# A change to a kernel

A Trainium2 kernel in raw Bass for eight cores. Each change is traced through the code before it is run; then its result is given, and at the end why.

## The inputs

From the reference program:

~~~python
D_MODEL = 1024
BATCH = 8
SEQ = 2048
DEPTH = 2
DEC_BATCH = 128
DEC_SEQ = 8
PAST_LEN = 16384
PAGE_SIZE = 128
H_A = 4
DV_A = D_MODEL // 2 // H_A
DK_A = DV_A // 2
GLA_LOWRANK = 16
GLA_TAU = 16.0
H_B = 4
DV_B = D_MODEL // 2 // H_B
DK_B = 128
H_C = 4
DK_C = D_MODEL // H_C
DV_C = 2 * DK_C
D_FF = ((8 * D_MODEL // 3 + 127) // 128) * 128
CHUNK = 64
ROPE_BASE = 10000.0
EPS = 1e-6
N_EVEN = (DEPTH + 1) // 2
N_ODD = DEPTH // 2
EVEN_SPLITS = (H_A * DK_A, H_A * DK_A, H_A * DV_A, H_A * DV_A, GLA_LOWRANK, H_B * DK_B, H_B * DK_B, H_B * DV_B, H_B * DV_B)
EVEN_IN = sum(EVEN_SPLITS)
ODD_SPLITS = (H_C * DK_C, H_C * DK_C, H_C * DV_C, H_C * DV_C)
ODD_IN = sum(ODD_SPLITS)
kernel_name = 'hybrid_gla_hgrn2_retnet_macaron_decode_step'
def setup_inputs(seed: int = 0) -> dict:
    key = jax.random.key(seed)
    ks = jax.random.split(key, 20)
    def nrm(k, shape, scale):
        return jax.random.normal(k, shape, jnp.float32) * scale
    return {
        'x_prompt': nrm(ks[0], (BATCH, SEQ, D_MODEL), 1.0),
        'x_sample': nrm(ks[1], (DEC_BATCH, DEC_SEQ, D_MODEL), 1.0),
        'state_gla': nrm(ks[2], (N_EVEN, DEC_BATCH, H_A, DK_A, DV_A), 0.5),
        'state_hgrn': nrm(ks[3], (N_EVEN, DEC_BATCH, H_B, DK_B, DV_B), 0.5),
        'state_ret': nrm(ks[4], (N_ODD, DEC_BATCH, H_C, DK_C, DV_C), 0.5),
        'norm_w': 1.0 + nrm(ks[5], (DEPTH, 6, D_MODEL), 0.05),
        'ffn_w_gate': nrm(ks[6], (DEPTH, 2, D_MODEL, D_FF), D_MODEL ** -0.5),
        'ffn_w_up': nrm(ks[7], (DEPTH, 2, D_MODEL, D_FF), D_MODEL ** -0.5),
        'ffn_w_down': nrm(ks[8], (DEPTH, 2, D_FF, D_MODEL), D_FF ** -0.5),
        'even_w_in': nrm(ks[9], (N_EVEN, D_MODEL, EVEN_IN), D_MODEL ** -0.5),
        'gla_w_gate2': nrm(ks[10], (N_EVEN, GLA_LOWRANK, H_A * DK_A), GLA_LOWRANK ** -0.5),
        'gla_b_gate': nrm(ks[11], (N_EVEN, H_A * DK_A), 0.1),
        'gla_norm_w': 1.0 + nrm(ks[12], (N_EVEN, DV_A), 0.05),
        'hgrn_lb_table': nrm(ks[13], (DEPTH + 1, H_B * DK_B), 0.5),
        'hgrn_norm_w': 1.0 + nrm(ks[14], (N_EVEN, DV_B), 0.05),
        'even_w_out': nrm(ks[15], (N_EVEN, H_A * DV_A + H_B * DV_B, D_MODEL), (H_A * DV_A + H_B * DV_B) ** -0.5),
        'odd_w_in': nrm(ks[16], (N_ODD, D_MODEL, ODD_IN), D_MODEL ** -0.5),
        'ret_norm_w': 1.0 + nrm(ks[17], (N_ODD, DV_C), 0.05),
        'odd_w_out': nrm(ks[18], (N_ODD, H_C * DV_C, D_MODEL), (H_C * DV_C) ** -0.5),
    }
~~~

## The kernel

This version passes the check below. Parts that the changes do not touch are left out, as marked.

~~~python
import numpy as np
import concourse.bass as bass
import concourse.mybir as mybir
from concourse.bass_utils import run_bass_kernel_spmd
F32, BF16 = mybir.dt.float32, mybir.dt.bfloat16
AF = mybir.ActivationFunctionType
ALU = mybir.AluOpType
D = 1024
NTOK = 2176
DFF = 2816
PAST = 16384
EPS = 1e-6
NCORE = 8
GAMMA = [1.0 - 2.0 ** (-5.0 - h) for h in range(4)]
BLOCKS = [[[0, 1, 2], [3, 4, 16]], [[5, 6, 7], [8, 9, 10]], [[11, 12, 13], [14, 15]]]
NB = 384
SAMPLE = 16
NWS = 10
NWD = 8
LAG = 7
NS0 = 3
def block_of(g, t):
    return 0 if t in BLOCKS[g][0] else 1
def cols_of(g, t):
    i = BLOCKS[g][block_of(g, t)].index(t)
    return slice(i * 128, (i + 1) * 128)
def width(g, b):
    return 128 * len(BLOCKS[g][b])
def late_width(g, b):
    return 128 * (len(BLOCKS[g][b]) + (g == 2) - (g == 0)) if b else width(g, b)
def width_at(g, b, l, late):
    return late_width(g, b) if l and late else width(g, b)
def tiles_of(g):
    return BLOCKS[g][0] + BLOCKS[g][1]
def norm_before(g, l, i):
    if i > 0:
        return (g, l, i - 1)
    return (g, 0, 5) if l else None
def weave(mains, steps):
    steps = list(steps)
    for m in mains:
        yield m
        if steps:
            yield from steps.pop(0)
    for s in steps:
        yield from s
MAINS = ("er", "ev", "eqb", "eq", "ek", "eg", "ox", "og", "ov")
def make_order():
    order = []
    add = order.append
    def squares(g, l, i, b, kc):
        return ("sq", g, l, i, b, kc)
    def apply(g, l, i, b, kcs):
        return [("ap", g, l, i, b, kc) for kc in kcs]
    def pre_norm(g, l, i, b):
        return [[("st", g, l, i, b)], apply(g, l, i, b, range(4)), apply(g, l, i, b, range(4, 8))]
    def norms(g, l, i, b):
        steps = [[("st", g, l, i, b)]]
        if (l, i) == (1, 5):
            steps += [apply(g, l, i, b, range(4)), apply(g, l, i, b, range(4, 8)) + [("yout", g, b)]]
            if g < 2:
                steps += [[("xin", g + 1, b)], [squares(g + 1, 0, 0, b, kc) for kc in range(8)]] + pre_norm(g + 1, 0, 0, b)
            return steps
        nxt = (g, 1, 0) if i == 5 else (g, l, i + 1)
        for k0 in range(0, 8, 2):
            steps.append([x for kc in (k0, k0 + 1) for x in (("ap", g, l, i, b, kc), squares(*nxt, b, kc))])
        return steps + pre_norm(*nxt, b)
    def ffn(g, l, f, steps, lag=LAG):
        def gu(j, b):
            return ("gu", g, l, f, j, b)
        def dn(m, b):
            return [("dn", g, l, f, m, b), squares(g, l, 4 * f + 1, b, m)]
        order.extend(weave([gu(j, 0) for j in range(lag)], steps))
        for j in range(lag, 22):
            order.extend([gu(j, 0), gu(j - lag, 1)])
        for m in range(8):
            order.extend(dn(m, 0))
            if m < lag:
                add(gu(22 - lag + m, 1))
        chain = norms(g, l, 4 * f + 1, 0)
        for m in range(8):
            order.extend(dn(m, 1))
            if chain:
                order.extend(chain.pop(0))
        for c in chain:
            order.extend(c)
        return norms(g, l, 4 * f + 1, 1)
    def outproj(g, l, steps=()):
        order.extend(x for y in weave([[("op", g, l, m, 0), squares(g, l, 3, 0, m)] for m in range(8)], [[s] for s in steps]) for x in y)
        chain = norms(g, l, 3, 0)
        for m in range(8):
            order.extend([("op", g, l, m, 1), squares(g, l, 3, 1, m)])
            if chain:
                order.extend(chain.pop(0))
        for c in chain:
            order.extend(c)
        return norms(g, l, 3, 1)
    def gla_proj(g, b):
        tiles = BLOCKS[g][b]
        values = [[("ev", g, 0, t)] for t in tiles]
        values[-2].append(("eg", g, 0, 0, b))
        values[-1].append(("eg", g, 0, 1, b))
        gates = [[("er", g, h, b)] for h in range(4)]
        gates[0].append(("et", g, 0, 0, b))
        gates[1].append(("et", g, 0, 1, b))
        return [[("elr", g, b)]] + values + gates + [[(k, g, c, b)] for c in range(2) for k in ("eq", "ek")]
    def hgrn_proj(g, b):
        mains = [[("eg", g, 1, c, b)] for c in range(4)] + [[("ev", g, 1, t)] for t in BLOCKS[g][b]]
        mains += [[("eqb", g, c, b)] for c in range(4)] + [[("er", g, h, b)] for h in range(4, 8)]
        for c in range(4):
            mains[c + 1].append(("ef", g, c, b))
            mains[c + 2].append(("et", g, 1, c, b))
            mains[c + 3].append(("ey", g, c, b))
            mains[max(c + 4, len(mains) - 6 + c)].append(("em", g, c, b))
        return mains
# ... lines 116 to 134 left out
        units = [[("sload", g, p)]] + [[("os", g, p, j, v)] for j in range(16) for v in range(2)]
# ... lines 136 to 145 left out
    def even(g, steps):
        before, seq = steps, []
        for b in range(2):
            for mx, proj in enumerate((gla_proj, hgrn_proj)):
                seq.extend(x for y in weave(proj(g, b), [[c] for c in before]) for x in y)
                before = even_attn(g, mx, b)
        order.extend(with_states(g, 0, seq))
        return before
    def odd_proj(g, h, b):
        return ([[("ox", g, h, 0, 0, b)], [("ox", g, h, 0, 1, b), ("orot", g, h, 0, b)],
                 [("ox", g, h, 1, 0, b)], [("ox", g, h, 1, 1, b), ("orot", g, h, 1, b)]]
                + [[("ov", g, h, t)] for t in BLOCKS[g][b]] + [[("og", g, h, d, b)] for d in range(4)])
# ... lines 158 to 173 left out
    def odd(g, steps):
        add(("orope", g))
        before, seq = steps, []
        for h in range(4):
            seq.append(("odq", g, h))
            for b in range(2):
                seq.extend(x for y in weave(odd_proj(g, h, b), [[c] for c in before]) for x in y)
                if g == 0 and h == 0 and b == 0:
                    seq.append(("xpark", g))
                before = odd_attn(g, h, b)
        order.extend(with_states(g, 1, seq))
        return before
# ... lines 186 to 188 left out
    order.extend(squares(0, 0, 0, 0, kc) for kc in range(8))
# ... lines 190 to 229 left out
def wd_of(u):
    return ("dn",) + u[1:5] if u[0] == "dn" else None
class Plan:
    RINGS = {"A": (0, 1), "B": (2, 3), "C": (4, 5), "F": (0, 1, 2), "f": (0, 1)}
    @staticmethod
    def rings(u):
        if u[0] == "gu":
            return "AB"
        if u[0] == "dn":
            return "C"
        if u[0] in ("er", "elr", "eg", "eqb", "eq", "ek", "ev", "og", "ox", "ov", "op"):
            return "f" if u[1] == 0 and (u[0][0] == "e" or u[:3] == ("op", 0, 0)) else "F"
        return ""
# ... lines 243 to 257 left out
class Sig:
    def __init__(self, nc, name, known, step):
        self.sem, self.known, self.step, self.n, self.at = nc.alloc_semaphore(name), known, step, 0, {}
    def tick(self, key):
        self.n += self.step
        self.at[key] = self.n
        return self.sem, self.step
    def value(self, key):
        return self.known[key] if self.known is not None else self.step
class Eng:
    def __init__(self, e):
        self.e, self.seen = e, {}
    def wait_ge(self, sig, key):
        v = sig.value(key)
        if self.seen.get(sig, 0) < v:
            self.seen[sig] = v
            self.e.wait_ge(sig.sem, v)
def _consts():
# ... lines 276 to 278 left out
    pos = np.concatenate([np.arange(2048), np.tile(PAST + np.arange(8), 16)]).astype(np.float32)
# ... lines 280 to 311 left out
CONST_SHAPES = dict(ident=[128, 128], ones=[128, 128], rope=[128, 2, NTOK], mask0=[128, 2, 128],
                    scanm=[128, 2, NB], epsr=[3, 4, 2, 128], dmt=[128, 4, 2, 128], dkc=[128, 4, 2], bm=[128, 16],
                    hm=[128, 2])
IN_SHAPES = dict(
# ... lines 316 to 320 left out
OUT_SHAPES = dict(yT=[D, NTOK], gla_p=[4, 64, 128], hgrn_p=[4, 128, 128], ret_p=[4, 256, 512],
                  gla_s=[16, 4, 64, 128], hgrn_s=[16, 4, 128, 128], ret_s=[16, 4, 256, 512])
def build(known=None):
    nc = bass.Bass("TRN2", target_bir_lowering=False)
    P = Plan()
    dr = {}
    for k, shp in IN_SHAPES.items():
        dr[k] = nc.dram_tensor(k, shp, F32, kind="ExternalInput").ap()
    for k, shp in CONST_SHAPES.items():
        dr[k] = nc.dram_tensor("c_" + k, shp, F32, kind="ExternalInput").ap()
    for k, shp in OUT_SHAPES.items():
        dr[k] = nc.dram_tensor(k, shp, F32, kind="ExternalOutput").ap()
    scr_ret = nc.dram_tensor("scr_ret", [4, 256, 512], F32, kind="Internal").ap()
    pk_x = nc.dram_tensor("pk_x", [128, 8, 128], F32, kind="Internal").ap()
    pk_q = nc.dram_tensor("pk_q", [4, 128, 2, 128], BF16, kind="Internal").ap()
    pk_v = nc.dram_tensor("pk_v", [4, 128, 512], BF16, kind="Internal").ap()
    pk_k = nc.dram_tensor("pk_k", [4, 128, 256], BF16, kind="Internal").ap()
    pk_g = nc.dram_tensor("pk_g", [4, 128, 4, 128], BF16, kind="Internal").ap()
    pk_o = nc.dram_tensor("pk_o", [4, 128, 512], F32, kind="Internal").ap()
    pk_h = nc.dram_tensor("pk_h", [2, 128, 4, 128], BF16, kind="Internal").ap()
    def sb(name, shape, dt):
        return nc.alloc_sbuf_tensor(name, shape, dt)
    X = [sb("X%d" % b, [128, 8, NB], F32) for b in range(2)]
    XN = [sb("XN%d" % b, [128, 8, NB], BF16) for b in range(2)]
    HB = [sb("HB%d" % b, [128, 22, NB], BF16) for b in range(2)]
    YB = [sb("YB%d" % b, [128, 8, NB], F32) for b in range(2)]
    flat = [y[:, :, :].rearrange("p a n -> p (a n)") for y in YB]
    FB, FG, TQ = ([flat[0][:, i * NB:(i + 1) * NB] for i in r] for r in ((0, 1), (2, 3), (4, 5, 6, 7)))
    FG.append(flat[1][:, 1024:1024 + NB])
    ZE = [flat[1][:, i * 512:(i + 1) * 512] for i in range(2)]
    WDR = sb("WDR", [128, NWD * 22 * 128], BF16)
    WD = [WDR[:, i * 2816:(i + 1) * 2816].rearrange("p (a n) -> p a n", a=22) for i in range(NWD)]
    QE = [WDR[:, i * 1536:(i + 1) * 1536].rearrange("p (a n) -> p a n", a=4) for i in (0, 1)]
    KE = [WDR[:, i * 1536:(i + 1) * 1536].rearrange("p (a n) -> p a n", a=4) for i in (2, 3)]
    VE = [WDR[:, i * 1536:(i + 1) * 1536].rearrange("p (a n) -> p a n", a=3) for i in (4, 5)]
    KT = [WDR[:, i * 1536:(i + 1) * 1536].rearrange("p (a n) -> p a n", a=3) for i in (6, 7)]
    SE = WDR[:, 13824:14848].bitcast(F32).rearrange("p (a n) -> p a n", a=4)
    TK = [WDR[:, 12288 + i * 768:12288 + (i + 1) * 768].bitcast(F32) for i in range(2)]
    SSQ = WDR[:, 15360:15616].rearrange("p (a n) -> p a n", a=2)
    SSV, SSK = WDR[:, 15616:16128], WDR[:, 16128:16384]
    S0F = [WDR[:, 16384 + i * 2048:18432 + i * 2048].bitcast(F32).rearrange("p (a n) -> p a n", a=2) for i in range(NS0)]
    ROPE = [WDR[:, b * 1536:(b + 1) * 1536].bitcast(F32).rearrange("p (a n) -> p a n", a=2) for b in range(2)]
    QK = [WDR[:, 3072 + b * 1536:4608 + b * 1536].rearrange("p (a n) -> p a n", a=4) for b in range(2)]
    VR = [WDR[:, 6144 + b * 1536:7680 + b * 1536].rearrange("p (a n) -> p a n", a=3) for b in range(2)]
    SR = [WDR[:, 9216 + i * 2048:11264 + i * 2048].bitcast(F32).rearrange("p (a n) -> p a n", a=2) for i in range(2)]
    SRB = [WDR[:, 13312 + i * 1024:14336 + i * 1024].rearrange("p (a n) -> p a n", a=2) for i in range(2)]
    QKF = flat[0][:, 0:4 * NB].rearrange("p (a n) -> p a n", a=4)
    QKC = flat[0][:, 4 * NB:6 * NB].rearrange("p (a n) -> p a n", a=2)
    QKS = flat[0][:, 6 * NB:8 * NB].rearrange("p (a n) -> p a n", a=2)
    ZR = [flat[1][:, b * 4 * NB:(b + 1) * 4 * NB].rearrange("p (a n) -> p a n", a=4) for b in range(2)]
    spare = [x[:, 16:22, :].rearrange("p a n -> p (a n)") for x in HB]
    SQ, VX = spare[0][:, 0:512], [spare[0][:, 512 + 512 * i:1024 + 512 * i] for i in range(2)]
    KX = [spare[0][:, 512 + 256 * i:768 + 256 * i] for i in range(2)]
    GS = spare[0][:, 1024:1536].rearrange("p (a n) -> p a n", a=4)
    KR = spare[0][:, 1536:2304].rearrange("p (a n) -> p a n", a=3)
    S0B = [spare[1][:, 1024 * i:1024 * i + 1024].rearrange("p (a n) -> p a n", a=2) for i in range(2)]
    LR = [spare[0][0:16, 1536 + NB * b:1536 + NB * (b + 1)] for b in range(2)]
    RS = [sb("RS%d" % b, [128, NB], F32) for b in range(2)]
    TMP = [sb("TMP%d" % i, [128, NB], F32) for i in range(2)]
    SGR = sb("SGR", [128, 2 * NB], F32)
    SGT = [SGR[:, i * NB:(i + 1) * NB] for i in range(2)]
    OS = SGR[:, 0:512]
    PT = [sb("PT%d" % i, [128, 512], BF16) for i in range(2)]
    RTN = sb("RTN", [128, 1024], F32)
    RT = [RTN[:, 0:512], RTN[:, 512:1024]]
    RTR = [RTN[:, b * NB:(b + 1) * NB] for b in range(2)]
    BC = [sb("BC%d" % i, [128, 3, 4], F32) for i in range(2)]
    EL = [sb("EL%d" % i, [128, 4, 16], F32) for i in range(2)]
    NOML = sb("NOML", [128, 4], F32)
    RTS = sb("RTS", [128, 128], F32)
    ST = [sb("SA", [128, 2, 128], F32), sb("SB", [128, 4, 128], F32)]
    STB = [[sb("SAb%d" % i, [128, 2, 128], BF16) for i in range(2)], [sb("SBb%d" % i, [128, 4, 128], BF16) for i in range(2)]]
    WSR = sb("WSR", [128, 2 * NWS, 8, 128], BF16)
    WS = [WSR[:, 2 * i:2 * i + 2, :, :] for i in range(NWS)]
    IDENT = sb("IDENT", [128, 128], BF16)
    ONES = sb("ONES", [128, 128], BF16)
    MASK0 = sb("MASK0", [128, 2, 128], F32)
    SCANM = sb("SCANM", [128, 2, NB], BF16)
    EPSR = sb("EPSR", [3, 4, 2, 128], BF16)
    DMT = [SGR[:, 512:768].rearrange("p (a n) -> p a n", a=2), sb("DMT1", [128, 2, 128], F32)]
    DKC = sb("DKC", [128, 4, 2], F32)
    BM = sb("BM", [128, 16], F32)
    HM = sb("HM", [128, 2], F32)
    NW = sb("NW", [128, 96], F32)
    NWH = sb("NWH", [128, 96], F32)
    W2 = sb("W2", [16, 256], BF16)
    NBG = sb("NBG", [128, 2], F32)
    GLANW = sb("GLANW", [128, 1], F32)
    HGNW = sb("HGNW", [128, 1], F32)
    RETNW = sb("RETNW", [128, 4], F32)
    LBT = sb("LBT", [128, 3, 4], F32)
    LB = sb("LB", [128, 4], F32)
    OML = sb("OML", [128, 4], F32)
    EX = [[sb("EX%d%d" % (i, b), [128, 4, 3, 4], F32) for b in range(2)] for i in range(2)]
    PS = [nc.alloc_psum_tensor("PS%d" % i, [128, 512], F32) for i in range(7)]
    PSN = 6
    PS7 = nc.alloc_psum_tensor("PS7", [128, 512], F32)
    PST, PSS = PS7[:, 0:256].bitcast(BF16), PS7[:, 256:512]
    sigs = {}
    def sig(name, step=1):
        sigs[name] = Sig(nc, name, known.get(name) if known else None, step)
        return sigs[name]
    d_nw = sig("d_nw", 16)
    d_const, d_constp = sig("d_const", 16), sig("d_constp", 16)
    d_x = [[sig("d_x%d%d" % (b, i), 16) for i in range(4)] for b in range(2)]
    d_y = [sig("d_y%d" % b, 16) for b in range(2)]
    d_ws = [sig("d_ws%d" % i, 16) for i in range(NWS)]
    d_wd = [sig("d_wd%d" % i, 16) for i in range(NWD)]
    d_rope = [sig("d_rope%d" % b, 16) for b in range(2)]
    d_dq = [sig("d_dq%d" % i, 16) for i in range(2)]
    d_s0 = [sig("d_s0%d" % i, 16) for i in range(NS0)]
    d_s0o = [sig("d_s0o%d" % i, 16) for i in range(NS0)]
    d_srld = [sig("d_srld%d" % i, 16) for i in range(2)]
    d_srst = [sig("d_srst%d" % i, 16) for i in range(2)]
    d_stout = sig("d_stout", 16)
    d_px, d_pq, d_pv, d_pk, d_pg, d_po, d_ph = (sig("d_p" + n, 16) for n in "xqvkgoh")
    d_ss, d_hs = sig("d_ss", 16), sig("d_hs", 16)
    c_dve, c_act = sig("c_dve"), sig("c_act")
    sq, stm, lnr, rsq, scl, apl = sig("sq"), sig("stm"), sig("lnr"), sig("rsq"), sig("scl"), sig("apl")
    gtm, upm, silu, hid, dnm, ycp = (sig(n) for n in ("gtm", "upm", "silu", "hid", "dnm", "ycp"))
    prm, pra, prd = sig("prm"), sig("pra"), sig("prd")
    ega, egd, scn, bcd, dif, tbl = (sig(n) for n in ("ega", "egd", "scn", "bcd", "dif", "tbl"))
# ... lines 443 to 449 left out
    def nwi(l, i, kc):
        return (l * 6 + i) * 8 + kc
    def qk_ready(g, mx, b):
        return (prd, ("ek", g, 1, b)) if mx == 0 else (emd, ("em", g, 3, b))
    def prompt_tiles(g, b):
        return sum(1 for t in BLOCKS[g][b] if t < SAMPLE)
    def block_done(E, g, mx, b):
        if b or g:
            g2, b2 = (g, 0) if b else (g - 1, 1)
            E.wait_ge(outm, ("eb", g2, mx, last_tile(g2, b2)))
            if last_tile(g2, b2) == SAMPLE:
                E.wait_ge(s0k, ("es", g2, mx, 15))
    def state_src(mx, j):
        if mx == 0:
            return dr["sgla"][j].rearrange("(c u) d v -> (u d) c v", u=2)
        return dr["shg"][j].rearrange("h d v -> d h v")
    def earlier_tile(g, t, n):
        i = tiles_of(g).index(t) - n
        return tiles_of(g)[i] if i >= 0 else None
    def last_tile(g, b):
        return BLOCKS[g][b][-1]
    def last_ret(g, b):
        return [t for t in BLOCKS[g][b] if t < SAMPLE][-1]
    def last_prompt(g):
        return [t for t in tiles_of(g) if t < SAMPLE][-1]
    def tensor_program(engine):
        E = Eng(engine)
        mm = engine.matmul
        emptied = {}
        def take(bank, by, key):
            if bank in emptied:
                E.wait_ge(*emptied[bank])
            emptied[bank] = (by, key)
            return PS[bank] if bank < 7 else PS7
        def weights_here(u):
            slots = []
            for c in ws_of(u):
                s = P.ws_place[c]
                E.wait_ge(d_ws[s], c)
                slots.append(WS[s])
            return slots
        def normed(g, l, i, b):
            E.wait_ge(apl, ("ap", g, l, i, b, 7))
        E.wait_ge(d_constp, "w2")
        E.wait_ge(c_dve, "masks")
        for u in P.order:
# ... lines 496 to 504 left out
            elif k == "gu":
# ... lines 506 to 509 left out
                for kc in range(8):
                    E.wait_ge(apl, ("ap", g, l, 4 * f, b, kc))
                    ins = mm(pg[:, 0:n], w[:, 0, kc, :], XN[b][:, kc, 0:n], start=kc == 0, stop=kc == 7)
                ins.then_inc(*gtm.tick(u))
# ... lines 514 to 517 left out
            elif k == "dn":
# ... lines 519 to 522 left out
                for j in range(22):
                    E.wait_ge(hid, ("gu", g, l, f, j, b))
                    ins = mm(py[:, 0:n], WD[m][:, j, :], HB[b][:, j, 0:n], start=j == 0, stop=j == 21)
                ins.then_inc(*dnm.tick(u))
            elif k == "op":
                _, g, l, m, b = u
# ... lines 529 to 533 left out
                else:
                    E.wait_ge(ogr, ("od", g, 3, b))
                    if g == 2 and b == 1:
                        E.wait_ge(ogr, ("sf", g, 3, 1))
                        E.wait_ge(d_hs, 1)
                py = take(P.bank[u, "F"], ycp, u)
                for kc in range(nkc):
                    ins = mm(py[:, 0:n], w[:, kc // 8 if l else m % 2, kc % 8, :], HB[b][:, kc, 0:n], start=kc == 0, stop=kc == nkc - 1)
                ins.then_inc(*dnm.tick(u))
            elif k in ("er", "elr", "eqb", "eq", "ek", "og", "ox") or (k == "eg" and u[2] == 1):
                b = u[-1]
# ... lines 545 to 654 left out
            elif k == "ob":
# ... lines 656 to 665 left out
                if inter:
                    before = earlier_tile(g, t, 1)
                    E.wait_ge(srb, ("ob", g, h, before) if before is not None else ("oload", g, h))
                po = take(3, *((ozd, ("oq", g, h, t)) if t < SAMPLE else (pra, u)))
                for d in range(4):
# ... lines 671 to 702 left out
                mm(ps[:, c0:c0 + 128], ONES[0:3, :], EPSR[0:3, h, kind, :], start=True, stop=False)
                E.wait_ge(osq, ("oq", g, h, t))
                for d in range(4):
                    ins = mm(ps[:, c0:c0 + 128], ONES[:, :], SQ[:, d * 128:(d + 1) * 128], start=False, stop=d == 3)
                ins.then_inc(*osm.tick(u))
    def scalar_program(engine):
        E = Eng(engine)
        act = engine.activation
        for u in P.order:
            k, g = u[0], u[1]
            if k == "sq":
                _, g, l, i, b, kc = u
                n = width_at(g, b, l, i >= 3)
                if i % 2 == 0:
                    before = norm_before(g, l, i)
                    if before is None:
                        E.wait_ge(d_x[b][kc // 2], (g, b))
                    else:
                        E.wait_ge(apl, ("ap",) + before + (b, kc))
                    src = X[b]
                else:
                    if i == 3:
                        E.wait_ge(ycp, ("op", g, l, kc, b))
                    else:
                        E.wait_ge(ycp, ("dn", g, l, i // 4, kc, b))
                    src = YB[b]
                act(out=XN[b][:, kc, 0:n], in_=src[:, kc, 0:n], func=AF.Square).then_inc(*sq.tick(u))
            elif k == "st":
                _, g, l, i, b = u
                n = width_at(g, b, l, i >= 3)
                E.wait_ge(stm, u)
                act(out=RS[b][:, 0:n], in_=PS[PSN][:, 0:n], func=AF.Ln, bias=EPS, scale=1.0 / D).then_inc(*lnr.tick(u))
                E.wait_ge(lnr, u)
                act(out=RS[b][:, 0:n], in_=RS[b][:, 0:n], func=AF.Exp, scale=-0.5).then_inc(*rsq.tick(u))
            elif k == "gu":
                _, g, l, f, j, b = u
                n = width_at(g, b, l, f)
                s = P.bank[u, "A"]
                if u[:6] == ("gu", 0, 1, 1, 0, 0):
                    E.wait_ge(d_po, 3)
                E.wait_ge(gtm, u)
                before = sgt_before.get(u)
                if before:
                    E.wait_ge(hid, before)
                act(out=SGT[s][:, 0:n], in_=PS[s][:, 0:n], func=AF.Silu).then_inc(*silu.tick(u))
                if u == ("gu", 0, 0, 0, 2, 1):
                    E.wait_ge(d_const, "lbt")
                    act(out=LBT[:, :, :], in_=LBT[:, :, :], func=AF.Exp).then_inc(*c_act.tick("lbt"))
            elif k == "dn":
                _, g, l, f, m, b = u
                n = width_at(g, b, l, f)
                if g > 0 and l == 0 and f == 0:
                    E.wait_ge(d_y[b], (g - 1, b))
                E.wait_ge(dnm, u)
                act(out=YB[b][:, m, 0:n], in_=PS[P.bank[u, "C"]][:, 0:n], func=AF.Copy).then_inc(*ycp.tick(u))
            elif k == "op":
                _, g, l, m, b = u
                n = width_at(g, b, l, 1)
                E.wait_ge(dnm, u)
                act(out=YB[b][:, m, 0:n], in_=PS[P.bank[u, "F"]][:, 0:n], func=AF.Copy).then_inc(*ycp.tick(u))
            elif k == "er":
                _, g, h, b = u
                n = width(g, b)
                E.wait_ge(prm, u)
                act(out=HB[b][:, h, 0:n], in_=PS[P.bank[u, "F"]][:, 0:n], func=AF.Silu).then_inc(*pra.tick(u))
            elif k == "elr":
                b = u[2]
# ... lines 770 to 884 left out
            elif k == "ec":
                R = RT[ec_place[u]]
# ... lines 887 to 892 left out
            elif k == "og":
                _, g, h, d, b = u
                n = width(g, b)
                E.wait_ge(prm, u)
                act(out=HB[b][:, h * 4 + d, 0:n], in_=PS[P.bank[u, "F"]][:, 0:n], func=AF.Silu).then_inc(*pra.tick(u))
            elif k == "ox":
                _, g, h, w, v, b = u
# ... lines 900 to 922 left out
            elif k == "os" and u[4] == 0:
# ... lines 924 to 926 left out
                before = ("os", g, p, j - 2, 0) if j >= 2 else None
                if before:
                    E.wait_ge(s0m, before)
                act(out=S0B[j % 2][:, :, :], in_=S0F[s][:, :, :], func=AF.Copy).then_inc(*s0c.tick(u))
    def vector_program(engine):
        E = Eng(engine)
        tt, ts, stt, copy = engine.tensor_tensor, engine.tensor_scalar, engine.scalar_tensor_tensor, engine.tensor_copy
        def mul(out, a, b2):
            return tt(out=out, in0=a, in1=b2, op=ALU.mult)
        def plus(out, a, b2):
            return tt(out=out, in0=a, in1=b2, op=ALU.add)
# ... lines 938 to 940 left out
        def bounds():
            E.wait_ge(d_const, "lbt")
            ts(out=NWH[:, :], in0=NW[:, :], scalar1=0.5, scalar2=None, op0=ALU.mult)
            ts(out=NBG[:, :], in0=NBG[:, :], scalar1=-1.0, scalar2=None, op0=ALU.mult)
            E.wait_ge(c_act, "lbt")
            plus(LB[:, :], LBT[:, 0, :], LBT[:, 1, :]).then_inc(*c_dve.tick("lb0"))
# ... lines 947 to 949 left out
            engine.reciprocal(out=LB[:, :], in_=LB[:, :]).then_inc(*c_dve.tick("lb2"))
            E.wait_ge(c_dve, "lb2")
            mul(LB[:, :], LB[:, :], LBT[:, 0, :]).then_inc(*c_dve.tick("lb3"))
            E.wait_ge(c_dve, "lb3")
            ts(out=OML[:, :], in0=LB[:, :], scalar1=-1.0, scalar2=1.0, op0=ALU.mult, op1=ALU.add).then_inc(*c_dve.tick("oml"))
            E.wait_ge(c_dve, "oml")
            ts(out=NOML[:, :], in0=OML[:, :], scalar1=-1.0, scalar2=None, op0=ALU.mult).then_inc(*c_dve.tick("ready"))
            E.wait_ge(c_dve, "ready")
        tmp = 0
        for u in P.order:
            k, g = u[0], u[1]
            if k == "ap":
                _, g, l, i, b, kc = u
                n, c = width_at(g, b, l, i >= 3), nwi(l, i, kc)
                E.wait_ge(rsq, ("st", g, l, i, b))
                if i % 2 == 0:
                    stt(out=XN[b][:, kc, 0:n], in0=X[b][:, kc, 0:n], scalar=NW[:, c:c + 1], in1=RS[b][:, 0:n], op0=ALU.mult, op1=ALU.mult).then_inc(*apl.tick(u))
                else:
                    w = NW if i == 3 else NWH
                    T = TMP[tmp % 2]
                    tmp += 1
                    stt(out=T[:, 0:n], in0=YB[b][:, kc, 0:n], scalar=w[:, c:c + 1], in1=RS[b][:, 0:n], op0=ALU.mult, op1=ALU.mult).then_inc(*scl.tick(u))
                    E.wait_ge(scl, u)
                    to = YB[b] if (l, i) == (1, 5) else X[b]
                    plus(to[:, kc, 0:n], X[b][:, kc, 0:n], T[:, 0:n]).then_inc(*apl.tick(u))
            elif k == "gu":
                _, g, l, f, j, b = u
                n = width_at(g, b, l, f)
                E.wait_ge(silu, u)
                E.wait_ge(upm, u)
                if u == ("gu", 1, 0, 0, 0, 1):
                    E.wait_ge(d_pg, 3)
                if u == ("gu", 0, 1, 1, 0, 0):
                    E.wait_ge(d_pk, 3)
                if u[:1] + u[3:] == ("gu", 1, 0, 0) and g == 1:
                    E.wait_ge(d_ph, l)
                mul(HB[b][:, j, 0:n], SGT[P.bank[u, "A"]][:, 0:n], PS[P.bank[u, "B"]][:, 0:n]).then_inc(*hid.tick(u))
                if u == ("gu", 0, 0, 0, 2, 1):
                    bounds()
            elif k == "ef":
# ... lines 990 to 992 left out
                if ef_before.get(u):
                    E.wait_ge(tbl, ef_before[u])
                    E.wait_ge(dif, ef_before[u])
                ts(out=FB[c % 2][:, 0:n], in0=FG[c % 3][:, 0:n], scalar1=OML[:, c:c + 1], scalar2=LB[:, c:c + 1], op0=ALU.mult, op1=ALU.add).then_inc(*egd.tick(u))
            elif k == "et":
                _, g, mx, c, b = u
                n, npt, kind = width(g, b), prompt_tiles(g, b), 1 if last_tile(g, b) == SAMPLE else 0
                F, src = FB[c % 2], TQ[c] if mx else FG[c % 3]
                E.wait_ge(ega, ("ef", g, c, b) if mx else (("eg", g, 0, c, b), 1))
                if et_before.get(u):
                    E.wait_ge(tbl, et_before[u])
                    E.wait_ge(dif, et_before[u])
                engine.tensor_tensor_scan(out=F[:, 0:n], data0=SCANM[:, kind, 0:n], data1=src[:, 0:n], initial=0.0, op0=ALU.mult, op1=ALU.add).then_inc(*scn.tick(u))
                E.wait_ge(scn, u)
                B, ends = BC[c % 2], F[:, 0:npt * 128].rearrange("p (i a m) -> p a i m", a=2, m=64)
# ... lines 1008 to 1027 left out
            elif k == "eq":
# ... lines 1029 to 1034 left out
                stt(out=QE[0][:, 2 * c, 0:n], in0=ps[:, 0:n], scalar=HM[:, 0:1], in1=TQ[c][:, 0:n], op0=ALU.mult, op1=ALU.mult)
                stt(out=QE[0][:, 2 * c + 1, 0:n], in0=ps[:, 0:n], scalar=HM[:, 1:2], in1=TQ[c][:, 0:n], op0=ALU.mult, op1=ALU.mult).then_inc(*prd.tick(u))
            elif k == "ek":
                _, g, c, b = u
# ... lines 1039 to 1041 left out
            elif k == "ea":
# ... lines 1043 to 1055 left out
                if 0 < t < SAMPLE:
# ... lines 1057 to 1059 left out
                    if t > 1:
                        before = [x for gg in range(g + 1) for x in tiles_of(gg) if x == t - 2]
                        E.wait_ge(outm, ("eb", [gg for gg in range(3) if before[0] in tiles_of(gg)][0], mx, before[0]))
                    mul(STB[mx][t % 2][:, :, :], ST[mx][:, :, :], EX[mx][b][:, 0:nch, 0, i:i + 1].broadcast_to([128, nch, 128])).then_inc(*stb.tick(u))
            elif k == "eb" and u[3] < SAMPLE:
# ... lines 1065 to 1083 left out
            elif k == "ez":
# ... lines 1085 to 1092 left out
                z = ZE[ez_place[u]].rearrange("p (a n) -> p a n", a=4)
                stt(out=z, in0=src, scalar=w[:, 0:1], in1=HB[b][:, mx * 4:mx * 4 + 4, cs], op0=ALU.mult, op1=ALU.mult).then_inc(*ozd.tick(u))
            elif k == "es":
                _, g, mx, j = u
# ... lines 1097 to 1099 left out
                if j >= 2:
                    E.wait_ge(s0k, ("es", g, mx, j - 2))
                ts(out=VX[j % 2][:, :], in0=VE[mx][:, BLOCKS[g][b].index(SAMPLE), :], scalar1=BM[:, j:j + 1], scalar2=None, op0=ALU.mult).then_inc(*s0v.tick(u))
                ps = PS[4 + j % 2]
                E.wait_ge(s0k, u)
# ... lines 1105 to 1155 left out
            elif k == "ob" and u[3] < SAMPLE:
                _, g, h, t = u
                before = earlier_tile(g, t, 1)
                if before is not None:
                    E.wait_ge(srb, ("ob", g, h, before))
                    E.wait_ge(std, (("ob", g, h, before), 1))
                elif g:
                    E.wait_ge(srb, ("oload", g, h))
                elif h >= 2:
                    E.wait_ge(d_srst[h % 2], (g, h - 2, 1))
                for v in range(2):
# ... lines 1167 to 1170 left out
                    else:
                        stt(out=st, in0=st, scalar=float(GAMMA[h] ** 128), in1=ps[:, :], op0=ALU.mult, op1=ALU.add).then_inc(*std.tick((u, v)))
            elif k == "os":
                _, g, p, j, v = u
                s = j % NS0
                if v == 0:
                    E.wait_ge(d_ss, p)
                    if j >= 2:
                        E.wait_ge(s0k, ("os", g, p, j - 2, 1))
                    ts(out=KX[j % 2][:, :], in0=SSK[:, :], scalar1=BM[:, j:j + 1], scalar2=None, op0=ALU.mult).then_inc(*s0v.tick(u))
                    E.wait_ge(s0m, u)
                    o = OS[:, :].rearrange("p (d n) -> p d n", d=4)[:, :, j * 8:j * 8 + 8]
                    plus(o, o, PSS[:, 0:32].rearrange("p (d n) -> p d n", d=4)).then_inc(*osd.tick(u))
                E.wait_ge(s0c, ("os", g, p, j, 0))
                E.wait_ge(s0k, u)
                stt(out=S0F[s][:, v, :], in0=S0F[s][:, v, :], scalar=float(GAMMA[p] ** 8), in1=PS[4 + v * (p % 2)][:, :], op0=ALU.mult, op1=ALU.add).then_inc(*s0u.tick(u))
            elif k == "sf" and u[3] == 0:
                _, g, p, i = u
# ... lines 1189 to 1193 left out
    def gpsimd_program(engine):
        E = Eng(engine)
        dma = engine.dma_start
        dma(out=IDENT[:, :], in_=dr["ident"]).then_inc(*d_constp.tick("ident"))
        dma(out=ONES[:, :], in_=dr["ones"]).then_inc(*d_constp.tick("ones"))
        dma(out=EPSR[:, :, :, :], in_=dr["epsr"]).then_inc(*d_constp.tick("epsr"))
        dma(out=SCANM[:, :, :], in_=dr["scanm"]).then_inc(*d_constp.tick("scanm"))
        dma(out=W2[:, :], in_=dr["w2"]).then_inc(*d_constp.tick("w2"))
        def load(n):
            c, s = P.ws[n], n % NWS
            if c[0] == "gu":
                _, g, l, f, j = c
                dma(out=WS[s][:, :, :, :], in_=dr["wgu"][l, f, j]).then_inc(*d_ws[s].tick(c))
            elif c[0] == "elr":
                dma(out=WS[s][:, 0, :, 0:16], in_=dr["elr"]).then_inc(*d_ws[s].tick(c))
            elif c[0] == "oo":
                dma(out=WS[s][:, :, :, :], in_=dr["owout"][c[2]].rearrange("p (a k) n -> p a k n", a=2)).then_inc(*d_ws[s].tick(c))
            else:
                w, c0 = ("ewin", c[2]) if c[0] == "e" else ("owin", c[2]) if c[0] == "o" else ("ewout", 2 * c[2])
                dma(out=WS[s][:, :, :, :], in_=dr[w][c0:c0 + 2].rearrange("a p k n -> p a k n")).then_inc(*d_ws[s].tick(c))
# ... lines 1214 to 1219 left out
        for b in range(2):
            for i in range(4):
                E.wait_ge(d_x[b][i], (0, b))
            for n in range(2, 4) if b == 0 else range(4, NWS):
                load(n)
        for u in P.order:
# ... lines 1226 to 1229 left out
            if u[0] == "ef":
# ... lines 1231 to 1233 left out
                if k1_before.get(u):
                    E.wait_ge(ekd, ("ey",) + k1_before[u][1:])
                engine.tensor_scalar(out=TMP[c % 2][:, 0:n], in0=FG[c % 3][:, 0:n], scalar1=NOML[:, c:c + 1], scalar2=OML[:, c:c + 1], op0=ALU.mult, op1=ALU.add).then_inc(*k1d.tick(u))
            if u[0] == "eb" and 0 < u[3] < SAMPLE:
                _, g, mx, t = u
# ... lines 1239 to 1243 left out
                E.wait_ge(tbl, ("et", g, mx, nch - 1, b))
                engine.tensor_tensor(out=SE[:, 0:nch, :], in0=ST[mx][:, :, :], in1=EX[mx][b][:, 0:nch, 1, i:i + 1].broadcast_to([128, nch, 128]), op=ALU.mult).then_inc(*ste.tick(u))
            if u[0] == "es":
                _, g, mx, j = u
# ... lines 1248 to 1250 left out
                st = S0F[s][:, 0, 0:nch * 128].rearrange("p (c v) -> p c v", c=nch)
                engine.tensor_tensor(out=st, in0=st, in1=EL[mx][:, 0:nch, j:j + 1].broadcast_to([128, nch, 128]), op=ALU.mult).then_inc(*s0e.tick(u))
            if u[0] == "ec":
                _, g, mx, t = u
# ... lines 1255 to 1257 left out
                r, z = (x.rearrange("p (a n) -> p a n", a=4) for x in (RT[ec_place[u]], ZE[ez_place[("ez",) + u[1:]]]))
                engine.tensor_tensor(out=HB[b][:, mx * 4:mx * 4 + 4, cs], in0=z, in1=r, op=ALU.mult).then_inc(*ogt.tick(u))
            if u[0] == "od":
                _, g, h, b = u
                n = 128 * prompt_tiles(g, b)
                E.wait_ge(ors, u)
                E.wait_ge(ozd, ("oq", g, h, last_ret(g, b)))
                for d in range(4):
                    ins = engine.tensor_tensor(out=HB[b][:, 4 * h + d, 0:n], in0=ZR[b][:, d, 0:n], in1=RTR[b][:, 0:n], op=ALU.mult)
                ins.then_inc(*ogr.tick(u))
            if u[0] == "sf" and u[3] == 1:
                _, g, p, i = u
                E.wait_ge(ors, u)
                E.wait_ge(ozd, ("sf", g, p, 0))
                for d in range(4):
                    out = GS[:, d, :] if g == 1 else HB[1][:, 4 * p + d, 256:384]
                    ins = engine.tensor_tensor(out=out, in0=OS[:, d * 128:(d + 1) * 128], in1=RTS[:, :], op=ALU.mult)
                ins.then_inc(*ogr.tick(u))
            first = u[:4] == ("gu", 0, 0, 0)
            if u[0] == "gu" and u[5] == 0 and (u[4] < NWD if not first else u[4] >= 6 and u[4] % 2 == 0):
                _, g, l, f, m, b = u
                m = m // 2 - 3 if first else m
                if f:
                    tiles = tiles_of(g)
                    if l == 0:
                        E.wait_ge(ogt, ("ec", g, 1, tiles[-1]))
                    else:
                        E.wait_ge(ogr, ("od", g, 3, 1))
                        for h in (2, 3):
                            E.wait_ge(d_srst[h % 2] if g < 2 else d_stout, (g, h, 1))
                    if g or l == 0:
                        for s in range(NS0):
                            j = max(j for j in range(16) if j % NS0 == s)
                            E.wait_ge(d_s0o[s], ("os", g, 2 * g - 2 + l, j, 1) if g else ("es", g, 1, j))
                    else:
                        E.wait_ge(d_pq, 3)
                        E.wait_ge(d_pv, 3)
                elif l or g:
                    E.wait_ge(dnm, ("dn", g if l else g - 1, 1 - l, 1, m, 1))
                c = ("dn", g, l, f, m)
                dma(out=WD[m], in_=dr["wd"][l, f, m]).then_inc(*d_wd[m].tick(c))
    def sync_program(engine):
        E = Eng(engine)
        dma = engine.dma_start
        xv = dr["xT"].rearrange("(kc p) t -> p kc t", p=128)
        yv = dr["yT"].rearrange("(kc p) t -> p kc t", p=128)
        dma(out=NW[:, :], in_=dr["nw"]).then_inc(*d_nw.tick("nw"))
        def constants():
            for name, dst in (("mask0", MASK0), ("dkc", DKC), ("bm", BM), ("hm", HM), ("bg", NBG),
                              ("glanw", GLANW), ("hgnw", HGNW), ("retnw", RETNW), ("lbt", LBT)):
                dma(out=dst[tuple(slice(None) for _ in dst.shape)], in_=dr[name]).then_inc(*d_const.tick(name))
        def load_state(u):
            k, g, h, j = u[:4]
            s = j % NS0
            before = s0_before.get(u)
            if before:
                E.wait_ge(d_s0o[s], before)
            E.wait_ge(dnm, ("dn", g, 0 if k == "es" else h % 2, 0, 7, 1))
            if k == "es":
                n, nc2 = (256, 2) if h == 0 else (512, 4)
                dma(out=S0F[s][:, 0, 0:n].rearrange("p (c v) -> p c v", c=nc2), in_=state_src(h, j)).then_inc(*d_s0[s].tick(u))
            else:
                dma(out=S0F[s][:, :, :], in_=dr["sret"][j, h].rearrange("(c p) v -> p c v", p=128)).then_inc(*d_s0[s].tick(u))
        def spans(g, b):
            n, c0 = 128 * prompt_tiles(g, b), BLOCKS[g][b][0] * 128
            yield slice(0, n), slice(c0, c0 + n)
            if last_tile(g, b) == SAMPLE:
                yield slice(n, n + 128), slice(2048, 2176)
        for u in P.order:
            k, g = u[0], u[1]
            if k == "xin":
                b = u[2]
                if g:
                    E.wait_ge(apl, ("ap", g - 1, 1, 5, b, 7))
                if g == 1 and b == 1:
                    E.wait_ge(d_px, 0)
                for i in range(4):
                    for cols, tokens in spans(g, b):
                        dma(out=X[b][:, 2 * i:2 * i + 2, cols], in_=xv[:, 2 * i:2 * i + 2, tokens]).then_inc(*d_x[b][i].tick((g, b)))
                if g == 2 and b == 1:
                    E.wait_ge(d_px, 0)
                    E.wait_ge(d_ph, 1)
                    dma(out=X[1][:, :, 256:384], in_=pk_x).then_inc(*d_hs.tick("x"))
                    for p in range(2):
                        dma(out=HB[1][:, 4 * p:4 * p + 4, 256:384], in_=pk_h[p]).then_inc(*d_hs.tick(p))
                if not g and b:
                    constants()
            elif k == "yout":
                b = u[2]
                n, c0 = late_width(g, b), BLOCKS[g][b][0] * 128
                E.wait_ge(apl, ("ap", g, 1, 5, b, 7))
                dma(out=yv[:, :, c0:c0 + n], in_=YB[b][:, :, 0:n]).then_inc(*d_y[b].tick((g, b)))
            elif k == "orope":
                for b in range(2):
                    E.wait_ge(dnm, ("dn", g, 1, 0, 7, 1))
                    for cols, tokens in spans(g, b):
                        dma(out=ROPE[b][:, :, cols], in_=dr["rope"][:, :, tokens]).then_inc(*d_rope[b].tick((g, b)))
            elif k == "xpark":
                E.wait_ge(apl, ("ap", 0, 1, 1, 1, 7))
                dma(out=pk_x, in_=X[1][:, :, 256:384]).then_inc(*d_px.tick(0))
            elif k == "park":
                _, g, h = u
                if h:
                    for d in (d_pq, d_pv, d_pk, d_pg, d_po):
                        E.wait_ge(d, h - 1)
                E.wait_ge(rot, ("orot", g, h, 0, 1))
                dma(out=pk_q[h], in_=QK[1][:, 0:2, 256:384]).then_inc(*d_pq.tick(h))
                E.wait_ge(pra, ("ov", g, h, SAMPLE))
                dma(out=pk_v[h], in_=VR[1][:, 2, :]).then_inc(*d_pv.tick(h))
                E.wait_ge(pra, ("og", g, h, 3, 1))
                dma(out=pk_g[h], in_=HB[1][:, 4 * h:4 * h + 4, 256:384]).then_inc(*d_pg.tick(h))
                E.wait_ge(scp, ("oa", g, h, SAMPLE))
                dma(out=pk_k[h], in_=KR[:, 2, :]).then_inc(*d_pk.tick(h))
                E.wait_ge(pra, ("ob", g, h, SAMPLE))
                dma(out=pk_o[h], in_=OS[:, :]).then_inc(*d_po.tick(h))
            elif k == "sload":
                _, g, p = u
                E.wait_ge(dnm, ("dn", g, p % 2, 0, 7, 1))
                for d in (d_pq, d_pv, d_pk, d_pg, d_po):
                    E.wait_ge(d, 3)
                if p == 1:
                    E.wait_ge(d_ph, 0)
                elif p:
                    E.wait_ge(ogr, ("sf", (p + 1) // 2, p - 1, 1))
                for dst, src in ((SSQ, pk_q[p]), (SSV, pk_v[p]), (SSK, pk_k[p]), (GS, pk_g[p]), (OS[:, :], pk_o[p])):
                    dma(out=dst, in_=src).then_inc(*d_ss.tick(p))
            elif k == "sf" and g == 1 and u[3] == 1:
                E.wait_ge(ogr, u)
                dma(out=pk_h[u[2]], in_=GS[:, :, :]).then_inc(*d_ph.tick(u[2]))
            elif k == "odq":
                _, g, h = u
                E.wait_ge(dnm, ("dn", g, 1, 0, 7, 1))
                if h >= 2:
                    E.wait_ge(scp, ("oa", g, h - 2, tiles_of(g)[-1]))
# ... lines 1392 to 1394 left out
            elif k == "oload":
                _, g, h = u
                E.wait_ge(dnm, ("dn", g, 1, 0, 7, 1))
                E.wait_ge(d_srst[h % 2], (g - 1, h, 1))
                if h >= 2:
# ... lines 1400 to 1445 left out
    def follow(table, ring, u, key):
        if ring in seen:
            table[u] = seen[ring]
        seen[ring] = key
# ... lines 1450 to 1452 left out
        elif u[0] in ("ea", "oa"):
# ... lines 1454 to 1457 left out
        elif u[0] in ("ez", "oq") or (u[0] == "sf" and u[3] == 0):
# ... lines 1459 to 1499 left out
        def _(e):
            tensor_program(e)
        @block.scalar
        def _(e):
            scalar_program(e)
        @block.vector
        def _(e):
            vector_program(e)
        @block.gpsimd
        def _(e):
            gpsimd_program(e)
        @block.sync
        def _(e):
            sync_program(e)
    return nc, {n: s.at for n, s in sigs.items()}
_NC_CACHE = {}
def _get_nc():
    if 0 not in _NC_CACHE:
        _, known = build()
        _NC_CACHE[0], _ = build(known)
    return _NC_CACHE[0]
# ... lines 1521 to 1572 left out
def kernel(**inputs):
    nc = _get_nc()
    maps = make_in_maps(**inputs)
    res = run_bass_kernel_spmd(nc, maps, core_ids=list(range(NCORE)))
    return assemble(res.results)
~~~

## The check

Each version is built for the chip and then run in the instruction-level simulator with its race detector on. The run must end, and the outputs must be finite and agree with the reference within bounds. A version can fail by a data race, a semaphore race, a deadlock, NaN or inf, wrong values, a read of memory that it has not written, or a refusal by the build. The simulator fills memory that was never written with NaN and refuses most reads of bytes that still belong to an earlier tile.

## Change 1, to the kernel above

~~~diff
--- before.py
+++ after.py
@@ -69,7 +69,8 @@
         def gu(j, b):
             return ("gu", g, l, f, j, b)
         def dn(m, b):
-            return [("dn", g, l, f, m, b), squares(g, l, 4 * f + 1, b, m)]
+            units = [("dn", g, l, f, m, b), squares(g, l, 4 * f + 1, b, m)]
+            return units + [("xpre", g + 1, b)] if (l, f, m) == (1, 1, 7) and g < 2 else units
         order.extend(weave([gu(j, 0) for j in range(lag)], steps))
         for j in range(lag, 22):
             order.extend([gu(j, 0), gu(j - lag, 1)])
@@ -347,6 +348,7 @@
     flat = [y[:, :, :].rearrange("p a n -> p (a n)") for y in YB]
     FB, FG, TQ = ([flat[0][:, i * NB:(i + 1) * NB] for i in r] for r in ((0, 1), (2, 3), (4, 5, 6, 7)))
     FG.append(flat[1][:, 1024:1024 + NB])
+    XH = [x[:, 0:16, :].rearrange("p a n -> p (a n)").bitcast(F32).rearrange("p (a n) -> p a n", a=8) for x in HB]
     ZE = [flat[1][:, i * 512:(i + 1) * 512] for i in range(2)]
     WDR = sb("WDR", [128, NWD * 22 * 128], BF16)
     WD = [WDR[:, i * 2816:(i + 1) * 2816].rearrange("p (a n) -> p a n", a=22) for i in range(NWD)]
@@ -422,6 +424,7 @@
         return sigs[name]
     d_nw = sig("d_nw", 16)
     d_const, d_constp = sig("d_const", 16), sig("d_constp", 16)
+    d_xh = [[sig("d_xh%d%d" % (b, i), 16) for i in range(4)] for b in range(2)]
     d_x = [[sig("d_x%d%d" % (b, i), 16) for i in range(4)] for b in range(2)]
     d_y = [sig("d_y%d" % b, 16) for b in range(2)]
     d_ws = [sig("d_ws%d" % i, 16) for i in range(NWS)]
@@ -715,11 +718,14 @@
                 n = width_at(g, b, l, i >= 3)
                 if i % 2 == 0:
                     before = norm_before(g, l, i)
-                    if before is None:
+                    src = X[b]
+                    if before is not None:
+                        E.wait_ge(apl, ("ap",) + before + (b, kc))
+                    elif g:
+                        E.wait_ge(d_xh[b][kc // 2], (g, b))
+                        src = XH[b]
+                    else:
                         E.wait_ge(d_x[b][kc // 2], (g, b))
-                    else:
-                        E.wait_ge(apl, ("ap",) + before + (b, kc))
-                    src = X[b]
                 else:
                     if i == 3:
                         E.wait_ge(ycp, ("op", g, l, kc, b))
@@ -731,6 +737,8 @@
                 _, g, l, i, b = u
                 n = width_at(g, b, l, i >= 3)
                 E.wait_ge(stm, u)
+                if g and (l, i) == (0, 0):
+                    E.wait_ge(apl, ("ap", g - 1, 1, 5, b, 7))
                 act(out=RS[b][:, 0:n], in_=PS[PSN][:, 0:n], func=AF.Ln, bias=EPS, scale=1.0 / D).then_inc(*lnr.tick(u))
                 E.wait_ge(lnr, u)
                 act(out=RS[b][:, 0:n], in_=RS[b][:, 0:n], func=AF.Exp, scale=-0.5).then_inc(*rsq.tick(u))
@@ -962,8 +970,11 @@
                 _, g, l, i, b, kc = u
                 n, c = width_at(g, b, l, i >= 3), nwi(l, i, kc)
                 E.wait_ge(rsq, ("st", g, l, i, b))
+                if (l, i) == (0, 1):
+                    E.wait_ge(d_x[b][kc // 2], (g, b))
                 if i % 2 == 0:
-                    stt(out=XN[b][:, kc, 0:n], in0=X[b][:, kc, 0:n], scalar=NW[:, c:c + 1], in1=RS[b][:, 0:n], op0=ALU.mult, op1=ALU.mult).then_inc(*apl.tick(u))
+                    src = XH[b] if g and (l, i) == (0, 0) else X[b]
+                    stt(out=XN[b][:, kc, 0:n], in0=src[:, kc, 0:n], scalar=NW[:, c:c + 1], in1=RS[b][:, 0:n], op0=ALU.mult, op1=ALU.mult).then_inc(*apl.tick(u))
                 else:
                     w = NW if i == 3 else NWH
                     T = TMP[tmp % 2]
@@ -1274,9 +1285,10 @@
                     ins = engine.tensor_tensor(out=out, in0=OS[:, d * 128:(d + 1) * 128], in1=RTS[:, :], op=ALU.mult)
                 ins.then_inc(*ogr.tick(u))
             first = u[:4] == ("gu", 0, 0, 0)
-            if u[0] == "gu" and u[5] == 0 and (u[4] < NWD if not first else u[4] >= 6 and u[4] % 2 == 0):
+            entry = 4 if u[0] == "gu" and u[2:4] == (0, 0) else 0
+            if u[0] == "gu" and u[5] == 0 and (0 <= u[4] - entry < NWD if not first else u[4] >= 6 and u[4] % 2 == 0):
                 _, g, l, f, m, b = u
-                m = m // 2 - 3 if first else m
+                m = m // 2 - 3 if first else m - entry
                 if f:
                     tiles = tiles_of(g)
                     if l == 0:
@@ -1325,7 +1337,13 @@
                 yield slice(n, n + 128), slice(2048, 2176)
         for u in P.order:
             k, g = u[0], u[1]
-            if k == "xin":
+            if k == "xpre":
+                b = u[2]
+                E.wait_ge(dnm, ("dn", g - 1, 1, 1, 7, b))
+                for i in range(4):
+                    for cols, tokens in spans(g, b):
+                        dma(out=XH[b][:, 2 * i:2 * i + 2, cols], in_=xv[:, 2 * i:2 * i + 2, tokens]).then_inc(*d_xh[b][i].tick((g, b)))
+            elif k == "xin":
                 b = u[2]
                 if g:
                     E.wait_ge(apl, ("ap", g - 1, 1, 5, b, 7))
@@ -1336,10 +1354,7 @@
                         dma(out=X[b][:, 2 * i:2 * i + 2, cols], in_=xv[:, 2 * i:2 * i + 2, tokens]).then_inc(*d_x[b][i].tick((g, b)))
                 if g == 2 and b == 1:
                     E.wait_ge(d_px, 0)
-                    E.wait_ge(d_ph, 1)
                     dma(out=X[1][:, :, 256:384], in_=pk_x).then_inc(*d_hs.tick("x"))
-                    for p in range(2):
-                        dma(out=HB[1][:, 4 * p:4 * p + 4, 256:384], in_=pk_h[p]).then_inc(*d_hs.tick(p))
                 if not g and b:
                     constants()
             elif k == "yout":
@@ -1348,6 +1363,10 @@
                 E.wait_ge(apl, ("ap", g, 1, 5, b, 7))
                 dma(out=yv[:, :, c0:c0 + n], in_=YB[b][:, :, 0:n]).then_inc(*d_y[b].tick((g, b)))
             elif k == "orope":
+                if g == 2:
+                    E.wait_ge(d_ph, 1)
+                    for p in range(2):
+                        dma(out=HB[1][:, 4 * p:4 * p + 4, 256:384], in_=pk_h[p]).then_inc(*d_hs.tick(p))
                 for b in range(2):
                     E.wait_ge(dnm, ("dn", g, 1, 0, 7, 1))
                     for cols, tokens in spans(g, b):
~~~

### Trace

1. The hunks in order.
- `dn(m, b)` in `ffn` appends `("xpre", g + 1, b)` after `m == 7` when l = f = 1 and g < 2.
- New view `XH[b]`: `HB[b][:, 0:16, :]` read as F32, shape [128, 8, 384].
- Eight new DMA semaphores `d_xh[b][i]`.
- Scalar `sq` for (g ≥ 1, 0, 0) waits on `d_xh` and reads `XH`.
- Scalar `st` for (g ≥ 1, 0, 0) gains a wait on `apl` ("ap", g-1, 1, 5, b, 7).
- Vector `ap` reads `XH` for (g ≥ 1, 0, 0). At (0, 1) it waits on `d_x`.
- The `WD` loads of f = 0, l = 0 move from j = 0..7 to j = 4..11 for g ≥ 1.
- Sync gains `xpre`: it waits on `dnm` and issues four DMAs into `XH[b]`.
- The `pk_h` loads into `HB[1]` rows 0..7, columns 256:384, leave `xin` and go to `orope` with g = 2.

2. Is the view sound? 16 rows × 384 × 2 bytes = 12288 bytes, and 8 × 384 × 4 = 12288. Rows 16..21 (`spare`) stay outside. F32 row a covers bf16 rows 2a and 2a+1, all columns. No SBUF is added. Both readers are ScalarE and VectorE on SBUF, and the start is a multiple of 4 bytes, so the operands are legal.

3. Who writes `XH` before its first read? For g = 1, b = 0, `spans(1, 0)` gives one span, columns 0:384, tokens 640:1024. Each `d_xh[0][i]` ticks once, to 16. Scalar waits `E.wait_ge(d_xh[b][kc // 2], (g, b))`, so kc = 0, 1 wait on i = 0, and kc = 6, 7 on i = 3. For g = 2 the value is 32. For (2, 1), `spans` gives 256 columns and `width_at(2, 1, 0, False)` is 256. No unwritten byte is read. Vector gets the data through `rsq`, which follows `stm`, whose matmuls consume the squares.

4. What did the old wait on `d_x` also protect? `xin` waits on `ap` (g-1, 1, 5, b, 7), so the old `sq` came after the last reader of `RS[b]`. The new `sq` does not. `RS[b]` is rewritten at `st`, and the added `E.wait_ge(apl, ("ap", g - 1, 1, 5, b, 7))` stands before the first write to it. `XN[b]`, which `sq` writes, was last read by the sum matmuls of norm (g-1, 1, 5), and Scalar already waited for their `stm`. Both are covered.

5. Is `X[b]` loaded before its first use? Its first reader in group g is now `ap` (0, 1). It carries `E.wait_ge(d_x[b][kc // 2], (g, b))`, placed before the `stt` and the `plus`. The load itself waits for the last `ap` of the earlier group. `d_x` reaches its next value only after those `ap` units, so no increment of a later group can meet this wait.

6. Can the later writer of `HB[b]` overtake the readers of `XH[b]`? The first is `mul(HB[b][:, j, 0:n], ...)` at `gu` (g, 0, 0, 0, b). It waits on `silu` and `upm`. The gate matmuls waited for `apl` with kc 0..7, so all eight `ap` reads have completed, and the squares before them too.

7. Does moving the `WD` loads break a trip? For g = 1: j = 4 gives m = 0, j = 8 gives m = 4, j = 11 gives m = 7, eight slots in all. Each waits `("dn", g - 1, 1, 1, m, 1)`, already earlier in the order. The first `dn` stands after `gu` j = 21 of block 0, so no cycle forms. For g = 0, `first` keeps j = 6, 8, ..., 20 and m = j // 2 - 3 = 0..7.

8. Are the `pk_h` loads in the right place? For g = 2, `XH[1]` row a spans bytes 0..1023 of its 1536, which covers bf16 row 2a including columns 256:384, so they could not stay in `xin`. At `orope` (2) there is no `dnm` wait in front of them. Sync has, however, passed an even-layer `sload` of group 2, if `with_states` places p = 2 there as `2 * g - 2 + l` indicates. It waits for ("dn", 2, 0, 0, 7, 1), which follows every `XH[1]` read. After those reads, group 2 uses only columns 0:256 of rows 0..7 of `HB[1]` until the late width applies, so nothing else touches those bytes. `d_hs` still ticks "x", 0, 1, and Tensor waits for key 1, value 48, the full total.

9. What did `HB[1]` hold when `xpre` (1, 1) overwrites it? Its only wait is `E.wait_ge(dnm, ("dn", g - 1, 1, 1, 7, b))`, here ("dn", 0, 1, 1, 7, 1). That covers the down matmuls, which read columns 0:`late_width(0, 1)` = 128 × (3 + 0 - 1) = 256. Columns 256:384 are not among them.

10. Who else reads columns 256:384 in group 0? `park` issues `dma(out=pk_g[h], in_=HB[1][:, 4 * h:4 * h + 4, 256:384])` with `d_pg.tick(h)`. For h = 3 it reads rows 12..15. Rows 0..11 are closed: `park` for h = 1, 2, 3 waits for h - 1. `xpre` (1, 1) for i = 3 writes `XH[1][:, 6:8, 0:384]`, which is exactly bf16 rows 12..15, all columns. So the two share bytes.

11. Who waits for `d_pg` key 3 before `xpre` (1, 1)? The printed waits are:
- `sload`, whose `E.wait_ge(d, 3)` first comes at p = 0 in group 1, later than `xpre`.
- Vector at `if u == ("gu", 1, 0, 0, 0, 1): E.wait_ge(d_pg, 3)`, which guarded the first writer of those columns in the old code. That `gu` comes after `ap` (1, 0, 0, 1, *), which itself reads data `xpre` has put there.

At the start of ffn (0, 1, 1) the kernel waits for `d_po` on Scalar, `d_pk` on Vector, `d_pq` and `d_pv` on GpSimd; `d_pg` is absent from all three. The `dnm` value therefore carries no knowledge of that DMA. Lines 1400 to 1445 and parts of `gpsimd_program` are left out, but nothing printed supplies this wait.

12. Does the shared SP queue order the two? The Trainium skill on DMA says DMAs through the same engine are not ordered for an author, that nothing orders them across the 16 engines, and that the available ordering is the completion semaphore. It does say that once a later descriptor of one queue completes, an earlier one has finished reading, so stale bytes in `pk_g` are unlikely on silicon. That is a per-ring property, not a semaphore edge. The kernel guards its like case explicitly: `xin` (1, 1) waits `d_px` 0 before overwriting the parked `X[1]` columns from the same queue. Here the read by `pk_g[3]` and the write by `xpre` have no such edge.

13. Other parked sources: `QK[1]`, `VR[1]`, `KR` and `OS` lie outside rows 0..15 of `HB`. `XH[0]` has no parked tile, since the sample tile is in block 1. For `xpre` (2, 1), `d_pg` has long been waited on through the `sload` units.

14. Weighing. Data, widths, the `RS` hazard and the `WD` shift hold on the printed lines. The moved `pk_h` loads hold through the `sload` wait. One fault remains: the new DMA into `HB[1]` rows 12..15, columns 256:384, is not ordered after the park DMA of `pk_g[3]`, because the only wait for it sits behind the overwrite. Values would probably come out right, so the race detector would be what stops it. The forecast is a data race at the end of group 0. Some doubt remains over hidden lines, and over whether the detector treats one queue as ordering a read before a write.

Verdict before the run: it fails with a data race (chance of passing: 17 in 100).

### Result

The version passed the check. It also gave the right result on a Trainium2 chip.

## Why change 1 passed

A near version failed with a data race:

~~~text
RaceCondition: Single-core race (core 0)
WRITE(RS0) without proper synchronization with prior op READ(RS0) which is DVE instruction #1031, but this WRITE is only synchronized with DVE instructions through #1016.
Prior Instruction I-33028 : DVE TensorScalarPtr out=[dt.float32@TMP1_set:[[384, 128], [1, 384]]] in=[dt.float32@YB0_set+2688:[[3072, 128], [1, 384]], dt.float32@NWH_set+95:[[96, 128], [1, 1]], dt.float32@RS0_set:[[384, 128], [1, 384]]] op0=AluOpType.mult reverse0=False op1=AluOpType.mult reverse1=False apply_transpose=False is_tensor_scalar_addr=False is_scalar_tensor_tensor=True is_tensor_tensor_scan=False negate_second_output=False  update:S[scl]++1
[cut]
~~~

From that version to this one:

~~~diff
--- before.py
+++ after.py
@@ -738,4 +738,6 @@
                 n = width_at(g, b, l, i >= 3)
                 E.wait_ge(stm, u)
+                if g and (l, i) == (0, 0):
+                    E.wait_ge(apl, ("ap", g - 1, 1, 5, b, 7))
                 act(out=RS[b][:, 0:n], in_=PS[PSN][:, 0:n], func=AF.Ln, bias=EPS, scale=1.0 / D).then_inc(*lnr.tick(u))
                 E.wait_ge(lnr, u)
~~~

The easiest break was `RS[b]`. In the kernel before the change, Scalar's squares for (g, 0, 0) with g ≥ 1 waited on `d_x`, whose load Sync issued only after `E.wait_ge(apl, ("ap", g - 1, 1, 5, b, 7))`. That chain also held back the following `st`. Now `sq` waits on `d_xh`, and `xpre` waits only on `dnm`, so the chain is gone. The wait added in `st` restores it before the Ln writes `RS[b]`.

The near version differs by exactly those two lines. Its message shows a DVE read of RS0 with YB0+2688 (7 × 384, so kc = 7) and NWH+95 ((1 × 6 + 5) × 8 + 7). This is the first `stt` of ("ap", ·, 1, 5, 0, 7). The printed part does not name the writing unit; it is likely the Ln of `st` for the next group. The awaited `apl` tick comes from the `plus` that follows this `stt` through `scl`.

The overwrite of `HB[1]` after the park of `pk_g[3]` also held. Both DMAs go out on Sync's queue with 128 partitions outermost. The Trainium skill's DMA page says that a later descriptor's completion in one queue means an earlier one has finished reading. That the detector applies this rule is likely, as no message shows it.

The trace in hindsight. Steps 11 and 12 went wrong. Step 12 cited the rule that an earlier descriptor has finished reading, then dismissed it as "a per-ring property, not a semaphore edge". It assumed without checking that the two DMAs might not share rings and that only an awaited `d_pg` could order them.

The printed shapes answer the first point. `HB[1][:, 4 * h:4 * h + 4, 256:384]` and `XH[b][:, 2 * i:2 * i + 2, cols]` both have 128 partitions outermost, so both spread over the same 16 engines by partition. The hazard is a read before a write, the direction the rule covers.

Step 11 also undervalued its own list. `pk_k[3]` and `pk_o[3]` are issued after `pk_g[3]` on that queue, and Vector and Scalar wait for them (`d_pk`, `d_po`, key 3) at ("gu", 0, 1, 1, 0, 0), before the `dnm` that `xpre` awaits. A full count for those later DMAs, split over the same engines, means that `pk_g[3]` has finished reading. So step 11's sentence that the `dnm` value "carries no knowledge of that DMA" was false, and so was the fault that step 14 built on it. The explicit `d_px` wait in `xin` proved nothing about necessity. Step 4 correctly closed the `RS` hazard.

To carry over. When an early load replaces one whose wait also guarded a shared scratch buffer, find that buffer's next writer and check that it waits for the last reader. For a DMA read followed by a DMA write of the same bytes, check queue, direction and engine split before calling it a race.
